# A change to a kernel

A Trainium2 kernel in Tile. Each change is traced through the code before it is run; then its result is given, and at the end why.

## The inputs

From the reference program:

~~~python
D_MODEL = 1024
BATCH = 1
SEQ = 512
DEPTH = 2
HEAD_DIM = 64
D_MIX = D_MODEL
N_HEADS_FOX = D_MIX // (2 * HEAD_DIM)
N_HEADS_DIL = D_MIX // (2 * HEAD_DIM)
D_FOX = N_HEADS_FOX * HEAD_DIM
D_DIL = N_HEADS_DIL * HEAD_DIM
N_IN = 4 * D_FOX + N_HEADS_FOX + 4 * D_DIL
PLE_DIM = 256
ROPE_THETA = 500000.0
ROPE_DIM = HEAD_DIM // 4
DILATED_PATTERNS = ((128, 1), (512, 4), (2048, 16))
BLOCK = 128
EPS = 1e-6
NEG = -1e30
FORGET_BIAS_INIT = 3.0
kernel_name = "fox_dilated_hybrid_heads"
_drawn_inputs = setup_inputs
def setup_inputs(seed: int = 0) -> dict:
    key = jax.random.key(seed)
    ks = jax.random.split(key, 12)
    f32 = jnp.float32
    x = jax.random.normal(ks[0], (BATCH, SEQ, D_MODEL), f32)
    p = jax.random.normal(ks[1], (DEPTH, BATCH, SEQ, PLE_DIM), f32)
    positions = jnp.broadcast_to(jnp.arange(SEQ, dtype=jnp.int32), (BATCH, SEQ))
    norm_g = 1.0 + 0.05 * jax.random.normal(ks[2], (DEPTH, D_MODEL), f32)
    w_in = jax.random.normal(ks[3], (DEPTH, D_MODEL, N_IN), f32) * D_MODEL ** -0.5
    b_f = FORGET_BIAS_INIT + 0.1 * jax.random.normal(ks[4], (DEPTH, N_HEADS_FOX), f32)
    qk_norm_g = 1.0 + 0.05 * jax.random.normal(ks[5], (DEPTH, 4, HEAD_DIM), f32)
    w_out = jax.random.normal(ks[6], (DEPTH, D_MIX, D_MODEL), f32) * D_MIX ** -0.5
    w_ple = jax.random.normal(ks[7], (DEPTH, PLE_DIM, D_MODEL), f32) * PLE_DIM ** -0.5
    ple_norm_g = 1.0 + 0.05 * jax.random.normal(ks[8], (DEPTH, D_MODEL), f32)
    w_ple_gate = jax.random.normal(ks[9], (DEPTH, D_MODEL, D_MODEL), f32) * D_MODEL ** -0.5
    return {"x": x, "p": p, "positions": positions, "norm_g": norm_g, "w_in": w_in,
            "b_f": b_f, "qk_norm_g": qk_norm_g, "w_out": w_out, "w_ple": w_ple,
            "ple_norm_g": ple_norm_g, "w_ple_gate": w_ple_gate}
def setup_inputs(seed=0):
    import zlib
    import numpy as np
    out = dict(_drawn_inputs(seed))
    spreads = {}
    factors = {'norm_g': 3.386, 'b_f': 57.072, 'qk_norm_g': 5.062, 'ple_norm_g': 15.858}
    for name, (base, spread) in spreads.items():
        noise = np.random.default_rng([zlib.crc32(name.encode()), seed]).standard_normal(out[name].shape)
        drawn = base * np.exp(spread * noise) if base else spread * noise
        out[name] = __import__('jax').numpy.asarray(drawn.astype(out[name].dtype))
    for name, factor in factors.items():
        out[name] = (out[name] * factor).astype(out[name].dtype)
    return out
~~~

## The kernel

This version passes the check below.

~~~python
import math
from contextlib import ExitStack
import numpy as np
import concourse.bass as bass
import concourse.tile as tile
from concourse import mybir
F32 = mybir.dt.float32
F32R = mybir.dt.float32r
I32 = mybir.dt.int32
AF = mybir.ActivationFunctionType
ALU = mybir.AluOpType
AX = mybir.AxisListType
PSUM = bass.MemoryType.PSUM
P = 128
S = 512
D = 1024
DEPTH = 2
NK = D // P
NT = S // P
NPAIR = 8
NDIL = 4
HD = 64
EPS = 1e-6
BIG = 1e30
QW = 384
QW0 = 392
SLOT = 3 * QW0
NSLOT = 5
NRAW = 3
WARM = 9
PZ = 2
ON_POOL = ()
C2S, C3A, C3B, CG = 5, 1, 7, 5
LATE = 0
PA, PB, PC = 0, 1, 2
HALF_PI = float(np.float32(math.pi / 2))
PI_SAFE = 3.1415925
def two_pi_parts():
    parts, rest = [], 2.0 * math.pi
    for _ in range(5):
        e = math.floor(math.log2(rest))
        q = 2.0 ** (e - 4)
        c = math.floor(rest / q) * q
        parts.append(c)
        rest -= c
    parts.append(float(np.float32(rest)))
    return parts
def constants():
    i = np.arange(P)[:, None]
    j = np.arange(P)[None, :]
    ident = (i == j).astype(np.float32)
    causal = np.where(j <= i, 0.0, BIG)
    blocks = []
    for b in (3, 2, 1, 0):
        dist = b * P + i - j
        c = (dist <= 128).astype(int) + (dist % 4 == 0) + (dist % 16 == 0)
        c = np.where(dist >= 0, c, 0)
        blocks.append(np.where(c > 0, -np.log(np.maximum(c, 1)), BIG))
    md = np.concatenate(blocks, axis=1)
    return np.ascontiguousarray(
        np.concatenate([ident, causal, md], axis=1).astype(np.float32))
NCST = 2 * P + S
INV_FREQ = (1.0, 0.1939227432012558, 0.03760603070259094, 0.007292664609849453,
            0.0014142135623842478, 0.00027424818836152554, 5.3182957344688475e-05,
            1.0313385246263351e-05)
class InOrder:
    def __init__(self, tc, eng):
        self.tc, self.eng = tc, eng
    def matmul(self, *a, **k):
        return self.tc.keep_in_program_order(self.eng.matmul(*a, **k))
    def transpose(self, *a, **k):
        return self.tc.keep_in_program_order(self.eng.transpose(*a, **k))
class Weights:
    def __init__(self, nc, wp, rp, specs):
        self.nc, self.wp, self.rp, self.specs = nc, wp, rp, specs
        self.n_dma = self.n_conv = 0
        self.raw = {}
        self.tiles = {}
        self.own = {}
        self.at = (0, 0)
        self.by_slice = 0
        self.slots = []
        self.freed = set()
    def load(self):
        i = self.n_dma
        if i >= len(self.specs) or i - self.n_conv >= NRAW:
            return False
        name, src = self.specs[i]
        n = src.shape[1] * src.shape[2]
        r = self.rp.tile([P, SLOT], F32, tag="raw", name="raw")
        self.nc.sync.dma_start(r[:, :n].rearrange("p (a b) -> p a b", a=src.shape[1]), src)
        self.raw[i] = (r, n)
        self.n_dma += 1
        return True
    def slice_load(self):
        i, k = self.at
        name, src = self.specs[i]
        m = src.shape[2]
        if k == 0:
            n = src.shape[1] * m
            self.raw[i] = (self.rp.tile([P, SLOT], F32, tag="raw", name="raw"), n)
            self.n_dma = i + 1
        self.nc.sync.dma_start(self.raw[i][0][:, k * m:(k + 1) * m], src[:, k, :])
        self.at = (i, k + 1) if k + 1 < src.shape[1] else (i + 1, 0)
    def slice_conv(self):
        i, k = self.n_conv, self.by_slice
        name, src = self.specs[i]
        a, m = src.shape[1:]
        n = a * m
        if k == 0:
            self.cur = self.slot(name, a, n)
        hi, lo = self.cur
        sl = slice(k * m, (k + 1) * m)
        self.split(hi[:, sl], lo[:, sl], self.raw[i][0][:, sl])
        self.by_slice += 1
        if self.by_slice == a:
            self.raw.pop(i)
            self.n_conv, self.by_slice = i + 1, 0
    def slot(self, name, a, n):
        hi = self.wp.tile([P, SLOT], F32R, tag="whi", name="whi")
        lo = self.wp.tile([P, SLOT], F32R, tag="wlo", name="wlo")
        self.tiles[name] = (hi[:, :n].rearrange("p (a b) -> p a b", a=a),
                            lo[:, :n].rearrange("p (a b) -> p a b", a=a))
        self.slots.append(name)
        return hi, lo
    def split(self, hi, lo, r):
        eng = self.nc.gpsimd if self.n_conv in ON_POOL else self.nc.vector
        if self.n_conv == 0 and self.by_slice < 2:
            self.first = self.nc.vector.tensor_copy(hi, r)
        else:
            self.nc.scalar.activation(hi, r, AF.Copy)
        self.lo = eng.tensor_tensor(lo, r, hi.bitcast(F32), op=ALU.subtract)
    def ready(self):
        if self.n_conv >= len(self.specs):
            return False
        if self.specs[self.n_conv][0] in self.own:
            return True
        i = len(self.slots) - NSLOT
        return i < 0 or self.slots[i] in self.freed
    def pump(self, count=1):
        for _ in range(count):
            if not self.ready():
                return
            self.conv()
    def conv(self):
        nc = self.nc
        i = self.n_conv
        while self.n_dma <= i:
            self.load()
        name, src = self.specs[i]
        r, n = self.raw.pop(i)
        a = src.shape[1]
        if name in self.own:
            for k, (hi, lo) in enumerate(zip(*self.own[name])):
                self.split(hi, lo, r[:, k * n // a:(k + 1) * n // a])
        else:
            hi, lo = self.slot(name, a, n)
            self.split(hi[:, :n], lo[:, :n], r[:, :n])
        self.n_conv += 1
        while self.load():
            pass
    def get(self, name):
        while name not in self.tiles:
            assert self.ready(), name
            self.conv()
        return self.tiles[name]
    def done(self, name):
        self.freed.add(name)
def trunk(tc, ap):
    nc = tc.nc
    V, A, G, T = nc.vector, nc.scalar, nc.gpsimd, InOrder(tc, nc.tensor)
    ctx = ExitStack()
    with ctx:
        cp = ctx.enter_context(tc.tile_pool(name="cp", bufs=1))
        wp = ctx.enter_context(tc.tile_pool(name="wp", bufs=NSLOT))
        rp = ctx.enter_context(tc.tile_pool(name="rp", bufs=NRAW))
        zp = ctx.enter_context(tc.tile_pool(name="zp", bufs=5))
        tp = ctx.enter_context(tc.tile_pool(name="tp", bufs=2))
        sp = ctx.enter_context(tc.tile_pool(name="sp", bufs=4))
        psA = ctx.enter_context(tc.tile_pool(name="psA", bufs=2, space=PSUM))
        psM = ctx.enter_context(tc.tile_pool(name="psM", bufs=2, space=PSUM))
        psS = ctx.enter_context(tc.tile_pool(name="psS", bufs=4, space=PSUM))
        dp = ctx.enter_context(tc.tile_pool(name="dp", bufs=1, space=bass.MemoryType.DRAM))
        def ptile(pool, tag):
            return pool.tile([P, S], F32, tag=tag, name=tag)
        def pair(pool, tag):
            return [ptile(pool, tag) for _ in range(2)]
        specs = []
        for l in range(DEPTH):
            for p in range(NPAIR):
                src = ap["wq0"][l] if p == 0 else ap["wq"][l, p - 1]
                for s, (k0, k1) in enumerate(((0, 3), (3, 6), (6, 8))):
                    specs.append((("q", l, p, s), src[:, k0:k1, :]))
                specs.append((("g", l, p), ap["wg"][l, p]))
            for d in range(NK):
                specs.append((("o", l, d), ap["wo"][l, d]))
            specs.append((("pt", l), ap["pT"][l]))
            for d in range(NK):
                if d % 4 == 0:
                    specs.append((("p", l, d // 4), ap["wple"][l, d // 4]))
                specs.append((("pg", l, d), ap["wpg"][l, d]))
        W = Weights(nc, wp, rp, specs)
        X = [cp.tile([P, NK, S], F32R, name=f"X{i}") for i in range(2)]
        Y = [cp.tile([P, NK, S], F32R, name=f"Y{i}") for i in range(2)]
        U = [cp.tile([P, S], F32, name=f"U{i}") for i in range(NK)]
        cst = cp.tile([P, NCST], F32, name="cst")
        ident = cst[:, 0:P]
        causal = cst[:, P:2 * P]
        mask_dil = cst[:, 2 * P:]
        tri = cp.tile([P, 4 * P], F32R, name="tri")
        lf = cp.tile([P, NT, 40], F32R, name="lf")
        invf = cp.tile([P, 8], F32, name="invf")
        gn = cp.tile([P, DEPTH, NK], F32, name="gn")
        gp = cp.tile([P, DEPTH, NK], F32, name="gp")
        gq = cp.tile([P, DEPTH, 4], F32, name="gq")
        gr = cp.tile([P, DEPTH, 2, 16], F32, name="gr")
        bf = cp.tile([P, DEPTH, 8], F32, name="bf")
        posi = cp.tile([P, NT], I32, name="posi")
        cosT = cp.tile([P, NT, 8], F32, name="cosT")
        sinT = cp.tile([P, NT, 8], F32, name="sinT")
        nsinT = cp.tile([P, NT, 8], F32, name="nsinT")
        Cg = cp.tile([P, NT, 4, 16], F32, name="Cg")
        Sg = cp.tile([P, NT, 4, 16], F32, name="Sg")
        mhalf = cp.tile([P, 1], F32, name="mhalf")
        ones1 = cp.tile([P, 1], F32, name="ones1")
        acc = cp.tile([P, S], F32, name="acc")
        Rh = cp.tile([P, S], F32, name="Rh")
        V2 = [cp.tile([P, NT, 2, P], F32R, name=f"V2{i}") for i in range(2)]
        QQ = [cp.tile([P, S], F32R, name=f"QQ{i}") for i in range(2)]
        KK = [cp.tile([P, S], F32R, name=f"KK{i}") for i in range(2)]
        MF = cp.tile([P, 20, P], F32, name="MF")
        PT = [cp.tile([P, 13, P], F32R, name=f"PT{i}") for i in range(2)]
        for l in range(DEPTH):
            W.own[("pt", l)] = (QQ, KK)
        fx = cp.tile([P, NT, 8], F32, name="fx")
        hs = dp.tile([NK, P, S], F32, name="hs")
        cd = dp.tile([8, S], F32, name="cd")
        ang = cp.tile([P, NT, 8], F32, name="ang")
        quarter = cp.tile([P, 1], F32, name="quarter")
        def rope_angles():
            pf = sp.tile([P, NT], F32, tag="pf", name="pf", bufs=1)
            G.tensor_copy(pf, posi)
            G.tensor_tensor(ang, pf[:, :, None].to_broadcast([P, NT, 8]),
                            invf[:, None, :].to_broadcast([P, NT, 8]), op=ALU.mult)
            magic = 1.5 * 2.0 ** 23
            two_pi = float(np.float32(2.0 * math.pi))
            kk, pr = sinT, cosT
            for parts in (two_pi_parts(), (two_pi, 2.0 * math.pi - two_pi)):
                G.tensor_scalar(kk, ang, 1.0 / (2.0 * math.pi), magic, op0=ALU.mult, op1=ALU.add)
                G.tensor_scalar(kk, kk, magic, 1.0, op0=ALU.subtract, op1=ALU.mult)
                for c in parts:
                    G.tensor_scalar(pr, kk, c, 1.0, op0=ALU.mult, op1=ALU.mult)
                    G.tensor_tensor(ang, ang, pr, op=ALU.subtract)
            G.tensor_scalar(ang, ang, PI_SAFE, -PI_SAFE, op0=ALU.min, op1=ALU.max)
            G.memset(quarter, HALF_PI)
        xs = ap["xT"]
        warm = QQ[0]
        V.memset(warm[:, :P].bitcast(F32), 0.0)
        V.memset(ones1, 0.0)
        wps = ptile(psM, "psM")
        A.activation(mhalf, ones1, AF.Exp)
        for i in range(WARM):
            T.matmul(wps, warm[:, :P], warm[:, None, :P].to_broadcast([P, NT, P]), start=True,
                     stop=True)
        A.dma_start(gn, ap["gn"])
        A.dma_start(posi, ap["pos"])
        for d in range(NK):
            nc.sync.dma_start(U[d], xs[d])
            if d < 6:
                W.slice_load()
        for i, v in enumerate(INV_FREQ):
            G.memset(invf[:, i:i + 1], v)
        rope_angles()
        V.memset(mhalf, -0.5)
        V.memset(ones1, 1.0)
        G.memset(tri[:, P:].bitcast(F32), 1.0)
        G.memset(lf.bitcast(F32), 0.0)
        def small_loads():
            for dst, name in ((cst, "cst"), (gp, "gp"), (gq, "gq")):
                nc.sync.dma_start(dst, ap[name])
            for l in range(DEPTH):
                a = ap["qkg"]
                nc.sync.dma_start(gr[:, l], bass.AP(tensor=a.tensor, offset=a.offset + (l * 4 + 2) * HD,
                                              ap=[[0, P], [HD, 2], [1, 16]]))
                a = ap["bf"]
                nc.sync.dma_start(bf[:, l], bass.AP(tensor=a.tensor, offset=a.offset + l * 8,
                                              ap=[[0, P], [1, 8]]))
        def scale_columns():
            V.scalar_tensor_tensor(tri[:, 0:P], causal, 1.0, ident, op0=ALU.min,
                                   op1=ALU.add)
            for l in range(DEPTH):
                for kind in (2, 3):
                    for b in (0, 64):
                        G.memset(gq[b:b + 16, l, kind:kind + 1], 1.0)
                for kind in (0, 2):
                    G.tensor_scalar(gq[:, l, kind:kind + 1], gq[:, l, kind:kind + 1], -0.125, 1.0,
                                    op0=ALU.mult, op1=ALU.mult)
        def rope_base(after):
            with tc.issue_after(after.ins):
                A.activation(sinT, ang, AF.Sin)
                A.activation(cosT, ang, AF.Abs)
                A.activation(cosT, cosT, AF.Sin, scale=-1.0, bias=quarter)
            V.tensor_scalar(nsinT, sinT, -1.0, None, op0=ALU.mult)
        def rope_tables(l):
            for kind in range(2):
                for half in range(2):
                    def out(tab):
                        return tab[:, :, kind * 2:kind * 2 + 2, half * 8:half * 8 + 8]
                    def b(t8):
                        return t8[:, :, None, :].to_broadcast([P, NT, 2, 8])
                    def g(h):
                        return gr[:, l, kind, h * 8:h * 8 + 8][:, None, None, :].to_broadcast(
                            [P, NT, 2, 8])
                    V.tensor_tensor(out(Cg), b(cosT), g(half), op=ALU.mult)
                    V.tensor_tensor(out(Sg), b(nsinT if half == 0 else sinT), g(1 - half),
                                    op=ALU.mult)
        last = {}
        def behind(*engines):
            st = ExitStack()
            for e in engines:
                st.enter_context(tc.issue_after(last[e].ins))
            return st
        def square_acc(h, d, E=V):
            if d == 0:
                A.activation(acc, h, AF.Square)
            else:
                sq = tp.tile([P, S], F32, tag="sqh", name="sqh")
                done = A.activation(sq, h, AF.Square)
                E.tensor_tensor(acc, acc, sq, op=ALU.add)
                return done
        def split_gh(dst, h, g, d):
            hi, lo = dst
            A.activation(hi[:, d], h, AF.Copy, scale=g)
            V.scalar_tensor_tensor(lo[:, d], h, g, hi[:, d].bitcast(F32), op0=ALU.mult,
                                   op1=ALU.subtract)
        def finish_stats(pool, tag):
            ps = ptile(pool, tag)
            for t in range(NT):
                T.matmul(ps[:, t:t + 1], acc[:, t * P:(t + 1) * P], ones1, start=True, stop=True)
            m = sp.tile([P, NT], F32, tag="m", name="m")
            r = sp.tile([P, NT], F32, tag="r", name="r")
            E = sp.tile([P, NT], F32, tag="E", name="E")
            rh = sp.tile([P, NT], F32, tag="rh", name="rh")
            V.tensor_scalar(m, ps[:, :NT], 1.0 / D, EPS, op0=ALU.mult, op1=ALU.add)
            G.tensor_tensor(r, m, mhalf.to_broadcast([P, NT]), op=ALU.pow)
            V.tensor_scalar(E, m, EPS, None, op0=ALU.mult)
            V.tensor_scalar(rh, r, 0.5, None, op0=ALU.mult)
            return r, E, rh
        def replicate(rh, pool, tag):
            ps = ptile(pool, tag)
            for t in range(NT):
                T.transpose(ps[:, t * P:(t + 1) * P], rh[:, t:t + 1].to_broadcast([P, P]), ident)
            A.activation(Rh, ps, AF.Copy)
        def mm3(out, lh, ll, rh_, rl, first, last):
            T.matmul(out, lh, rh_, start=first, stop=False)
            T.matmul(out, lh, rl, start=False, stop=False)
            T.matmul(out, ll, rh_, start=False, stop=last)
        def proj(l, p, t, u, ps, k0, k1):
            w = QW0 if p == 0 else QW
            for k in range(k0, k1):
                s, kk = min(k // 3, 2), k - 3 * min(k // 3, 2)
                wh, wl = W.get(("q", l, p, s))
                tk = slice(t * P, (t + 1) * P)
                mm3(ps[:, :w], u[0][:, k, tk], u[1][:, k, tk], wh[:, kk, :], wl[:, kk, :],
                    k == 0, k == NK - 1)
                if t == NT - 1 and k in (2, 5, 7):
                    W.done(("q", l, p, s))
        def evac_proj_a(l, p, t, ps, st):
            if p == 0:
                sq = U[t][:, :2 * P].rearrange("p (h d) -> p h d", h=4)
            else:
                sq = tp.tile([P, 4, HD], F32, tag="sq", name="sq", bufs=1)
            A.activation(sq, ps[:, :2 * P].rearrange("p (h d) -> p h d", h=4), AF.Square)
            ms = sp.tile([P, 4], F32, tag="ms", name="ms")
            V.tensor_reduce(ms, sq, axis=AX.X, op=ALU.add)
            V.tensor_scalar(ms, ms, 1.0 / HD, st["E"][:, t:t + 1], op0=ALU.mult, op1=ALU.add)
            f = sp.tile([P, 4], F32, tag="f", name="f")
            G.tensor_tensor(f, ms, mhalf.to_broadcast([P, 4]), op=ALU.pow)
            if p == 0:
                V.scalar_tensor_tensor(fx[:, t], ps[:, QW:QW0], st["r"][:, t:t + 1], bf[:, l],
                                       op0=ALU.mult, op1=ALU.add)
            v2 = V2[p % 2]
            vps = ps[:, 2 * P:QW].rearrange("p (h d) -> p h d", h=2)
            last["A"] = A.activation(v2[:, t, :, 0:HD], vps, AF.Copy, scale=st["r"][:, t:t + 1])
            V.scalar_tensor_tensor(v2[:, t, :, HD:P], vps, st["r"][:, t:t + 1],
                                   v2[:, t, :, 0:HD].bitcast(F32), op0=ALU.mult, op1=ALU.subtract)
            return f
        def evac_proj_b(l, p, t, ps, f):
            z = zp.tile([P, 4, HD], F32, tag="z", name="z")
            last["V"] = V.tensor_tensor(z, ps[:, :2 * P].rearrange("p (h d) -> p h d", h=4),
                                        f[:, :, None].to_broadcast([P, 4, HD]), op=ALU.mult)
            if p < NDIL:
                E = V if t == NT - 1 or p == 0 else G
                tm = sp.tile([P, 4, 16], F32, tag="tm", name="tm", bufs=1)
                E.tensor_tensor(tm[:, :, 0:8], z[:, :, 8:16], Sg[:, t, :, 0:8], op=ALU.mult)
                E.tensor_tensor(tm[:, :, 8:16], z[:, :, 0:8], Sg[:, t, :, 8:16], op=ALU.mult)
                E.tensor_tensor(z[:, :, 0:16], z[:, :, 0:16], Cg[:, t], op=ALU.mult)
                done = E.tensor_tensor(z[:, :, 0:16], z[:, :, 0:16], tm, op=ALU.add)
                if E is V:
                    last["V"] = done
            return z
        def gate_mm(l, p, u, ps, k0, k1):
            wh, wl = W.get(("g", l, p))
            for k in range(k0, k1):
                mm3(ps, wh[:, k, :], wl[:, k, :], u[0][:, k], u[1][:, k], k == 0, k == NK - 1)
            if k1 == NK:
                W.done(("g", l, p))
        def gate_evac(p, ps):
            gt = U[5 + p % 2]
            th = tp.tile([P, S], F32, tag="sqh", name="sqh")
            last["V"] = V.tensor_tensor(gt, ps, Rh, op=ALU.mult)
            return (lambda: A.activation(th, gt, AF.Tanh)), lambda: V.scalar_tensor_tensor(gt, th, 1.0, gt, op0=ALU.add, op1=ALU.mult)
        def log_forget(l):
            t = [sp.tile([P, NT, 8], F32, tag=f"lf{i}", name=f"lf{i}", bufs=1) for i in range(4)]
            y, w, lw, e = t
            V.tensor_scalar(y, fx, -1.0, None, op0=ALU.mult)
            V.tensor_tensor(y, y, fx, op=ALU.max)
            A.activation(y, y, AF.Exp, scale=-1.0)
            V.tensor_scalar(w, y, 1.0, None, op0=ALU.add)
            A.activation(lw, w, AF.Ln)
            V.tensor_scalar(e, w, 1.0, None, op0=ALU.subtract)
            V.tensor_tensor(e, y, e, op=ALU.subtract)
            V.reciprocal(w, w)
            V.tensor_tensor(e, e, w, op=ALU.mult)
            V.tensor_tensor(lw, lw, e, op=ALU.add)
            V.scalar_tensor_tensor(fx, fx, 0.0, lw, op0=ALU.min, op1=ALU.subtract)
            A.activation(lf[:, :, 0:8], fx, AF.Copy)
            V.tensor_tensor(lf[:, :, 32:40], fx, lf[:, :, 0:8].bitcast(F32), op=ALU.subtract)
        def cumulate():
            ps = ptile(psM, "psM")
            for t in range(NT):
                n = (NT - t) * P
                T.matmul(ps[0:40, S - n:], lf[:, t], tri[:, :n], start=(t == 0),
                         stop=(t == NT - 1))
            c = tp.tile([8, S], F32, tag="ob", name="c")
            A.activation(c, ps[32:40], AF.Copy)
            V.tensor_tensor(c, ps[0:8], c, op=ALU.add)
            nc.sync.dma_start(cd, c)
        HALF = (slice(0, 64), slice(64, P))
        def fox_mask(j, qt):
            x0 = 7 + 3 * qt if j == 0 else 12 - 4 * qt
            return MF[:, x0:x0 + qt + 1].rearrange("p a b -> p (a b)")
        def bias_rows(a):
            for qt in range(NT):
                for j in range(2):
                    h = 2 * (a - NDIL) + j
                    n = (qt + 1) * P
                    nc.sync.dma_start(fox_mask(j, qt), cd[h:h + 1, :n].to_broadcast([P, n]))
        def bias_causal():
            for x in (MF[:, 7:20:4], MF[:, 3:13:3]):
                last["V"] = V.tensor_tensor(x, x, causal[:, None, :].to_broadcast([P, NT, P]), op=ALU.add)
        def flip(dst, src):
            for h in range(2):
                T.transpose(dst[h], src[HALF[h]], ident[HALF[h], HALF[h]])
        def att_z(z):
            ps = pair(psM, "psM")
            for t in range(NT):
                for c in (0, 2):
                    o = (c // 2 * NT + t) * 64
                    flip([x[:, o:o + 64] for x in ps],
                         z[t][:, c:c + 2].rearrange("p h d -> p (h d)"))
            return ps
        def att_qk(l, a, ps):
            kinds = (2, 3) if a < NDIL else (0, 1)
            g = gq[:, l, kinds[0]:kinds[0] + 1]
            hi, lo = (x.rearrange("p (t h c) -> p h t c", h=2, t=NT) for x in QQ)
            for h in range(2):
                src = ps[h][:, :256].rearrange("p (t c) -> p t c", t=NT)
                A.activation(hi[:, h], src, AF.Copy, scale=g)
                V.scalar_tensor_tensor(lo[:, h], src, g, hi[:, h].bitcast(F32), op0=ALU.mult,
                                       op1=ALU.subtract)
            g = gq[:, l, kinds[1]:kinds[1] + 1]
            hi, lo = (x.rearrange("p (h c) -> p h c", h=2) for x in KK)
            for h in range(2):
                src = ps[h][:, 256:]
                A.activation(hi[:, h], src, AF.Copy, scale=g)
                V.scalar_tensor_tensor(lo[:, h], src, g, hi[:, h].bitcast(F32), op0=ALU.mult,
                                       op1=ALU.subtract)
        def keys(x, j, nt):
            return x.rearrange("p (h t c) -> p t h c", h=2, t=NT)[HALF[j], :nt]
        def pseg(j, qt):
            if qt == 3:
                return U[3 * j][:, :]
            if qt == 2:
                return U[3 * j + 1][:, :384]
            if qt == 1:
                return U[2][:, 256 * j:256 * j + 256]
            return U[3 * j + 1][:, 384:512]
        def att_s(a):
            fox = a >= NDIL
            b3, b2, pm = pair(psS, "psS"), pair(psS, "psS"), pair(psM, "psM")
            tiles = {}
            for qt in (3, 2, 1, 0):
                n = (qt + 1) * P
                for j in range(2):
                    tiles[(j, qt)] = (pm[j][:, 256:384], pm[j][:, :256], b2[j][:, :384], b3[j])[qt]
                for i, (x, y) in enumerate(((0, 0), (0, 1), (1, 0))):
                    for j in range(2):
                        T.matmul(tiles[(j, qt)], QQ[x][HALF[j], qt * P:(qt + 1) * P],
                                 keys(KK[y], j, qt + 1), start=i == 0, stop=i == 2)
            for qt in (3, 2, 1, 0):
                n = (qt + 1) * P
                for j in range(2):
                    seg = pseg(j, qt)
                    mx = sp.tile([P, 1], F32, tag="mx", name="mx", bufs=8)
                    sm = sp.tile([P, 1], F32, tag="sm", name="sm", bufs=8)
                    mask = fox_mask(j, qt) if fox else mask_dil[:, S - n:]
                    V.tensor_tensor_reduce(seg, tiles[(j, qt)][:, :n], mask, 1.0, 3e38,
                                           ALU.add, ALU.min, mx)
                    last["A"] = A.activation(seg, seg, AF.Exp, bias=mx, scale=-1.0,
                                             accum_out=sm)
                    last["V"] = V.reciprocal(sm, sm)
                    G.tensor_scalar(seg, seg, sm, 1.0, op0=ALU.mult, op1=ALU.mult)
        KOFF = (1, 5, 8, 10)
        def att_blocks():
            return [[pseg(j, qt)[:, kt * P:(kt + 1) * P] for kt in range(NT)
                     for qt in range(kt, NT)] for j in range(2)]
        def att_tp(banks):
            for j, blocks in enumerate(att_blocks()):
                for i in range(8):
                    flip([x[:, i * 64:i * 64 + 64] for x in banks[j]], blocks[i])
        def att_tp2(b0):
            for j, blocks in enumerate(att_blocks()):
                for i in range(2):
                    T.transpose(b0[:, (2 * j + i) * P:(2 * j + i + 1) * P], blocks[i + 8], ident)
        def halve(hi, lo, src):
            last["A"] = A.activation(hi, src, AF.Copy)
            last["V"] = V.tensor_tensor(lo, src, hi.bitcast(F32), op=ALU.subtract)
        def att_pt2(b0, j=None, pt=PT):
            jj = range(2) if j is None else range(j, j + 1)
            for x0, x1 in ((jj[0], jj[-1] + 1),):
                src = b0[:, 2 * P * x0:2 * P * x1].rearrange("p (a b) -> p a b", b=P)
                halve(*[x[:, 9 + 2 * x0:9 + 2 * x1] for x in pt], src)
        def att_pt(j, banks, pt=PT):
            for h in range(2):
                halve(*[x[:, 1:9, HALF[h]] for x in pt],
                      banks[j][h].rearrange("p (a c) -> p a c", a=8))
        def att_pv(a, j, pt=PT, pool=psS, tag="psS"):
            ps = ptile(pool, tag)
            v2 = V2[a % 2]
            for i in range(2):
                for kt in range(NT):
                    if kt < 2:
                        rhs = pt[i][:, KOFF[kt]:KOFF[kt] + NT - kt]
                    elif kt == 2:
                        rhs = pt[i][:, 8:10 + 2 * j:1 + 2 * j]
                    else:
                        rhs = pt[i][:, 10 + 2 * j]
                    T.matmul(ps[:, kt * P:], v2[:, kt, j], rhs, start=(kt == 0 and i == 0),
                             stop=(kt == NT - 1 and i == 1))
            b = slice(64 * j, 64 * j + 64)
            tm = tp.tile([HD, S], F32, tag="ob", name="ob")
            last["A"] = A.activation(tm, ps[64:128], AF.Copy)
            last["V"] = V.tensor_tensor(U[7][b], ps[0:64], tm, op=ALU.add)
        def att_o(a, dst):
            V.tensor_tensor(U[7], U[7], U[5 + a % 2], op=ALU.mult)
            last["A"] = A.activation(dst[0][:, a], U[7], AF.Copy)
            last["V"] = V.tensor_tensor(dst[1][:, a], U[7], dst[0][:, a].bitcast(F32),
                                        op=ALU.subtract)
        gh, oo = X, Y
        stats0 = None
        def four():
            return pair(psA, "psA") + pair(psM, "psM")
        first = four()
        for d in range(NK):
            if d == 0:
                W.slice_conv()
                with tc.issue_after(W.first.ins):
                    split_gh(gh, U[d], gn[:, 0, d:d + 1], d)
            else:
                split_gh(gh, U[d], gn[:, 0, d:d + 1], d)
                W.slice_conv()
            if d == 2:
                W.slice_load()
                W.slice_load()
                small_loads()
            tail = square_acc(U[d], d)
            if d == NK - 1:
                while W.load():
                    pass
                W.pump(PZ)
                stats0 = finish_stats(psS, "psS")
                rope_base(tail)
                rope_tables(0)
            if d < 3:
                wh, wl = (x[:, d * QW0:(d + 1) * QW0] for x in W.cur)
                for i in range(3):
                    for t in range(NT):
                        T.matmul(first[t][:, :QW0], gh[i % 2][:, d, t * P:(t + 1) * P],
                                 wl if i == 2 else wh, start=d == 0 and i == 0, stop=False)
            if d == 2:
                W.done(("q", 0, 0, 0))
            for t in range(NT if d > 2 else 0):
                proj(0, 0, t, gh, first[t], d, d + 1)
        for l in range(DEPTH):
            u = gh
            st = {}
            zs = {}
            cur = {}
            def pj(p, t, k0=0, k1=NK):
                if k0 == 0:
                    cur[t] = ptile(psA, "psA")
                proj(l, p, t, u, cur[t], k0, k1)
            def ev(p, t):
                f = evac_proj_a(l, p, t, cur[t], st)
                zs[(p, t)] = evac_proj_b(l, p, t, cur[t], f)
            dps = {}
            def part(d, k0, k1, ps=None):
                if k0 == 0:
                    dps[d] = ptile(psA, "psA") if ps is None else ps
                wh, wl = W.get(("o", l, d))
                for k in range(k0, k1):
                    mm3(dps[d], wh[:, k, :], wl[:, k, :], oo[0][:, k], oo[1][:, k], k == 0,
                        k == NK - 1)
                if k1 == NK:
                    W.done(("o", l, d))
            def zt(p):
                return [zs[(p, t)] for t in range(NT)]
            if l > 0:
                first = four()
                for t in (2, 3, 0, 1):
                    proj(l, 0, t, u, first[t], 0, NK - 1)
                stats0 = finish_stats(psS, "psS")
                for t in range(NT):
                    proj(l, 0, t, u, first[t], NK - 1, NK)
            st["r"], st["E"], rh = stats0
            W.pump(PA)
            W.pump(PB)
            fs = {}
            for t in range(NT + 1):
                if t < NT:
                    cur[t] = first[t]
                    fs[t] = evac_proj_a(l, 0, t, cur[t], st)
                if t > 0:
                    zs[(0, t - 1)] = evac_proj_b(l, 0, t - 1, cur[t - 1], fs[t - 1])
                if t == 1:
                    W.pump(PC)
            gps = ptile(psS, "psS")
            gate_mm(l, 0, u, gps, 0, NK)
            replicate(rh, psS, "psS")
            if l == 0:
                scale_columns()
            tanh, rest = gate_evac(0, gps)
            tanh()
            for p in range(1, NPAIR):
                a, b = p - 1, p - 2
                if p == 1:
                    pj(p, 0)
                    pj(p, 1)
                    with behind("A", "V"):
                        log_forget(l)
                    ev(p, 0)
                    with behind("V"):
                        rest()
                    att_qk(l, 0, att_z(zt(0)))
                    W.pump(2)
                else:
                    pj(p, 0, 0, 6)
                    att_pv(b, 0)
                    att_pt(1, tps)
                    pj(p, 0, 6, NK)
                    pj(p, 1, 0, 3)
                    att_pv(b, 1)
                    pj(p, 1, 3, NK)
                    ev(p, 0)
                    with behind("A", "V"):
                        W.pump()
                    att_o(b, oo)
                ev(p, 1)
                if p > 1:
                    with behind("A", "V"):
                        W.pump()
                if a >= NDIL:
                    with behind("V"):
                        bias_causal()
                pj(p, 2)
                ev(p, 2)
                att_s(a)
                if NDIL <= p < NPAIR and a >= NDIL:
                    bias_rows(p)
                pj(p, 3)
                ev(p, 3)
                if p == NDIL:
                    cumulate()
                    bias_rows(p)
                gps = ptile(psA, "psA")
                gate_mm(l, p, u, gps, 0, NK)
                with behind("A", "V"):
                    W.pump()
                tps = [pair(psS, "psS") for _ in range(2)]
                att_tp(tps)
                pqk = att_z(zt(p))
                tpb = ptile(psA, "psA")
                att_tp2(tpb)
                tanh, rest = gate_evac(p, gps)
                att_pt(0, tps)
                with behind("A"):
                    tanh()
                att_pt2(tpb)
                with behind("A", "V"):
                    W.pump()
                last["V"] = W.lo
                att_qk(l, p, pqk)
                with behind("V"):
                    rest()
            a, b = NPAIR - 1, NPAIR - 2
            part(0, 0, 5)
            att_pv(b, 0)
            att_pt(1, tps)
            with behind("A", "V"):
                W.pump()
            last["V"] = W.lo
            with behind("V"):
                bias_causal()
            part(0, 5, 6)
            part(1, 0, 3)
            att_pv(b, 1)
            part(1, 3, 5)
            att_o(b, oo)
            att_s(a)
            with behind("A", "V"):
                W.pump()
            PT1 = [x.rearrange("p k s -> p (k s)")[:, :13 * P].rearrange("p (a b) -> p a b", a=13)
                   for x in u]
            part(1, 5, 6)
            W.pump()
            part(0, 6, 7)
            part(1, 6, 7)
            part(2, 0, 5, ptile(psS, "psS"))
            W.pump()
            tps = [pair(psM, "psM"), pair(psS, "psS")]
            tpb = ptile(psS, "psS")
            att_tp(tps)
            att_tp2(tpb)
            part(2, 5, 7)
            att_pt(0, tps)
            att_pt2(tpb, 0)
            att_pt(1, tps, PT1)
            att_pt2(tpb, 1, PT1)
            att_pv(a, 0, PT, psM, "psM")
            att_pv(a, 1, PT1)
            W.pump()
            part(3, 0, 7, ptile(psS, "psS"))
            att_o(a, oo)
            src = xs if l == 0 else hs
            for d in range(NK):
                nc.sync.dma_start(U[d], src[d])
            pg = X if gh is X else Y
            for d in range(NK):
                part(d, 7 if d < 4 else 0, NK, ptile(psS, "psS") if d > 5 else None)
                V.tensor_tensor(U[d], U[d], dps[d], op=ALU.add)
                split_gh(pg, U[d], gp[:, l, d:d + 1], d)
                square_acc(U[d], d)
                W.pump()
            nxt = Y if gh is X else X
            gps = {}
            pps = {}
            def pgate(d, k0, k1, c=slice(0, S)):
                if d not in gps or c.start > 0:
                    gps[d] = ptile(psM, "psM") if d == 2 else ptile(psA, "psA")
                wh, wl = W.get(("pg", l, d))
                for k in range(k0, k1):
                    mm3(gps[d][:, c], wh[:, k, :], wl[:, k, :], pg[0][:, k, c], pg[1][:, k, c],
                        k == 0, k == NK - 1)
                if k1 == NK and c.stop == S:
                    W.done(("pg", l, d))
            def gated_a(d, c):
                th = tp.tile([P, S], F32, tag="sqh", name="sqh")
                last["V"] = V.tensor_tensor(th[:, c], gps[d][:, c], Rh[:, c], op=ALU.mult)
                A.activation(th[:, c], th[:, c], AF.Tanh)
                return th
            def gated_b(d, c, th):
                V.scalar_tensor_tensor(th[:, c], th[:, c], 1.0, pps[d][:, c], op0=ALU.add,
                                       op1=ALU.mult)
                V.scalar_tensor_tensor(U[d][:, c], th[:, c], 0.5, U[d][:, c], op0=ALU.mult,
                                       op1=ALU.add)
            def gated(d, c):
                gated_b(d, c, gated_a(d, c))
            def ple(d, n=slice(0, S)):
                pps[d] = ptile(psS, "psS")
                wh, wl = W.get(("p", l, d // 4))
                for k in range(2):
                    c = slice((d % 4) * P, (d % 4 + 1) * P)
                    mm3(pps[d][:, n], wh[:, k, c], wl[:, k, c], QQ[k][:, n], KK[k][:, n], k == 0,
                        k == 1)
                if d % 4 == 3 and n.stop == S:
                    W.done(("p", l, d // 4))
            for d in range(NK):
                if d == 0:
                    ple(0)
                    pgate(0, 0, NK - 1)
                    ple(1)
                    pgate(1, 0, NK - 1)
                    pgate(0, NK - 1, NK)
                    _, _, rh = finish_stats(psM, "psM")
                    pgate(1, NK - 1, NK)
                    ple(2)
                    replicate(rh, psM, "psM")
                    ple(3)
                elif d > 1:
                    end = l == DEPTH - 1 and d == NK - 1
                    if d > 3 and not end:
                        ple(d)
                    if not end:
                        pgate(d, 0, NK)
                if l < DEPTH - 1:
                    gated(d, slice(0, S))
                    nc.sync.dma_start(hs[d], U[d])
                    split_gh(nxt, U[d], gn[:, l + 1, d:d + 1], d)
                    square_acc(U[d], d)
                elif d < NK - 1:
                    gated(d, slice(0, S))
                    nc.sync.dma_start(ap["out"][d], U[d])
                else:
                    halves = (slice(0, 256), slice(256, S))
                    ths = []
                    for c in halves:
                        pgate(d, 0, NK, c)
                        ths.append(gated_a(d, c))
                    for c, th in zip(halves, ths):
                        ple(d, c)
                        gated_b(d, c, th)
                        nc.sync.dma_start(ap["out"][d][:, c], U[d][:, c])
                with behind(*("V" if d == 0 else "")):
                    W.pump()
                if d == 2 and l + 1 < DEPTH:
                    with behind("V"):
                        rope_tables(l + 1)
            gh, oo = nxt, pg
def layout(inputs):
    f = {k: np.asarray(v) for k, v in inputs.items()}
    c = np.ascontiguousarray
    w = f["w_in"].reshape(DEPTH, NK, P, -1)
    w = w.transpose(0, 2, 1, 3)
    offs = {"q": (0, 2056), "k": (512, 2568), "v": (1024, 3080), "g": (1536, 3592)}
    def cols(kind, p):
        o = offs[kind][1] + p * P if p < NDIL else offs[kind][0] + (p - NDIL) * P
        return w[..., o:o + P]
    wq = [np.concatenate([cols("q", p), cols("k", p), cols("v", p)], axis=-1) for p in range(NPAIR)]
    wq0 = np.concatenate([wq[0], w[..., 2048:2056]], axis=-1)
    def tiles(a):
        L, K, N = a.shape
        return c(a.reshape(L, K // P, P, N // P, P).transpose(0, 3, 2, 1, 4))
    g = f["qk_norm_g"]
    return {
        "xT": c(f["x"].reshape(S, D).T.reshape(NK, P, S)),
        "pT": c(f["p"].reshape(DEPTH, S, 2, P).transpose(0, 3, 2, 1)),
        "pos": c(f["positions"].reshape(NT, P).T),
        "gn": c(f["norm_g"].reshape(DEPTH, NK, P).transpose(2, 0, 1)),
        "gp": c(f["ple_norm_g"].reshape(DEPTH, NK, P).transpose(2, 0, 1)),
        "gq": c(np.concatenate([g, g], axis=-1).transpose(2, 0, 1)),
        "qkg": c(g),
        "bf": c(f["b_f"]),
        "wq0": c(wq0),
        "wq": c(np.stack(wq[1:], axis=1)),
        "wg": c(np.stack([cols("g", p) for p in range(NPAIR)], axis=1)),
        "wo": tiles(np.concatenate([f["w_out"][:, 512:], f["w_out"][:, :512]], axis=1)),
        "wpg": tiles(f["w_ple_gate"]),
        "wple": c(f["w_ple"].reshape(DEPTH, 2, P, 2, 512).transpose(0, 3, 2, 1, 4)),
        "cst": constants(),
    }
def kernel(**inputs):
    import concourse.bacc as _bacc
    import concourse.tile as _tile
    from concourse import mybir as _mybir
    from concourse.bass_utils import run_bass_kernel_spmd as _run
    nc = _bacc.Bacc("TRN2", target_bir_lowering=False, num_devices=1)
    arrays, ap = {}, {}
    for name, a in layout(inputs).items():
        arrays[f"in_{name}_dram"] = a
        ap[name] = nc.dram_tensor(f"in_{name}_dram", a.shape, _mybir.dt.from_np(a.dtype),
                                  kind="ExternalInput").ap()
    ap["out"] = nc.dram_tensor("out_0_dram", (NK, P, S), F32, kind="ExternalOutput").ap()
    with _tile.TileContext(nc) as tc:
        trunk(tc, ap)
    r = _run(nc, [arrays], core_ids=[0])
    got = r.results[0]["out_0_dram"]
    return np.ascontiguousarray(got.reshape(D, S).T).reshape(1, S, D)
~~~

## The check

Each version is built for the chip and then run in the instruction-level simulator with its race detector on. The run must end, and the outputs must be finite and agree with the reference within bounds. A version can fail by a data race, a semaphore race, a deadlock, NaN or inf, wrong values, a read of memory that it has not written, or a refusal by the build. The simulator fills memory that was never written with NaN and refuses most reads of bytes that still belong to an earlier tile. Tile gives a tile its slot at its first write; tiles of one tag take their slots in the order in which the code first writes them, while other ready work may be reordered; a deadlock over slots is found when the kernel is built.

## Change 1, to the kernel above

~~~diff
--- before.py
+++ after.py
@@ -28,6 +28,7 @@
 NSLOT = 5
 NRAW = 3
 WARM = 9
+EARLY = 4
 PZ = 2
 ON_POOL = ()
 C2S, C3A, C3B, CG = 5, 1, 7, 5
@@ -452,13 +453,19 @@
         def flip(dst, src):
             for h in range(2):
                 T.transpose(dst[h], src[HALF[h]], ident[HALF[h], HALF[h]])
-        def att_z(z):
+        def z_blocks(z):
             ps = pair(psM, "psM")
+            blocks = []
             for t in range(NT):
                 for c in (0, 2):
                     o = (c // 2 * NT + t) * 64
-                    flip([x[:, o:o + 64] for x in ps],
-                         z[t][:, c:c + 2].rearrange("p h d -> p (h d)"))
+                    blocks.append(([x[:, o:o + 64] for x in ps],
+                                   z[t][:, c:c + 2].rearrange("p h d -> p (h d)")))
+            return ps, blocks
+        def att_z(z):
+            ps, blocks = z_blocks(z)
+            for d, s in blocks:
+                flip(d, s)
             return ps
         def att_qk(l, a, ps):
             kinds = (2, 3) if a < NDIL else (0, 1)
@@ -515,14 +522,20 @@
         def att_blocks():
             return [[pseg(j, qt)[:, kt * P:(kt + 1) * P] for kt in range(NT)
                      for qt in range(kt, NT)] for j in range(2)]
-        def att_tp(banks):
+        def att_tp(banks, b0, more=()):
+            a, b = [], []
             for j, blocks in enumerate(att_blocks()):
-                for i in range(8):
-                    flip([x[:, i * 64:i * 64 + 64] for x in banks[j]], blocks[i])
-        def att_tp2(b0):
-            for j, blocks in enumerate(att_blocks()):
-                for i in range(2):
-                    T.transpose(b0[:, (2 * j + i) * P:(2 * j + i + 1) * P], blocks[i + 8], ident)
+                a += [([x[:, i * 64:i * 64 + 64] for x in banks[j]], blocks[i]) for i in range(8)]
+                b += [([b0[:, n * P + h * 64:n * P + h * 64 + 64] for h in range(2)], blocks[8 + i])
+                      for i, n in enumerate((2 * j, 2 * j + 1))]
+            a += more
+            order = a + b, a[:EARLY] + b + a[EARLY:]
+            for n, both in enumerate(zip(*order)):
+                for h, (d, s) in enumerate(both):
+                    T.transpose(d[h], s[HALF[h]], ident[HALF[h], HALF[h]])
+                if n == EARLY + len(b) - 1:
+                    seen = sp.tile([P, 1], F32, tag="seen", name="seen")
+                    A.activation(seen, b0[:, P - 1:P], AF.Copy)
         def halve(hi, lo, src):
             last["A"] = A.activation(hi, src, AF.Copy)
             last["V"] = V.tensor_tensor(lo, src, hi.bitcast(F32), op=ALU.subtract)
@@ -688,10 +701,9 @@
                 with behind("A", "V"):
                     W.pump()
                 tps = [pair(psS, "psS") for _ in range(2)]
-                att_tp(tps)
-                pqk = att_z(zt(p))
+                pqk, blocks = z_blocks(zt(p))
                 tpb = ptile(psA, "psA")
-                att_tp2(tpb)
+                att_tp(tps, tpb, blocks)
                 tanh, rest = gate_evac(p, gps)
                 att_pt(0, tps)
                 with behind("A"):
@@ -730,8 +742,7 @@
             W.pump()
             tps = [pair(psM, "psM"), pair(psS, "psS")]
             tpb = ptile(psS, "psS")
-            att_tp(tps)
-            att_tp2(tpb)
+            att_tp(tps, tpb)
             part(2, 5, 7)
             att_pt(0, tps)
             att_pt2(tpb, 0)
~~~

### Trace

1. The hunks in order.
- `EARLY = 4`: a new constant.
- `z_blocks`: allocates the `psM` pair and returns 8 (destination pair, `z` source) blocks; `att_z` flips them as before.
- `att_tp(banks, b0, more)`: lists `a` (16 blocks, plus 8 from `more`) and `b` (4 blocks into `b0`). Half h=0 runs in order `a + b`, half h=1 in order `a[:4] + b + a[4:]`. The full-height transposes into `b0` become pairs of 64-row transposes. A new `seen` tile in pool `sp` takes a ScalarE read of `b0[:, 127:128]`.
- Main loop: `pqk` (psM), `tpb` (psA) and `tps` (4 psS) are written in one interleaved stream.
- Tail: `att_tp(tps, tpb)` with `tps` on psM and psS and `tpb` on psS.

2. Are values and shapes kept? Before, `T.transpose(b0[:, n*P:(n+1)*P], block, ident)` wrote out[k, q] for 128 values of q. Now half h reads `s[HALF[h]]`, shape [64, 128], and writes [128, 64] to columns `n*P + h*64` onward: out[k, n*128 + 64h + q'] = block[64h + q', k]. That is the same layout. With n = 2j + i, n takes 0..3 and columns 0..511 are covered. Both orders are permutations of the same list, so each block gets both halves exactly once. `ident[HALF[h], HALF[h]]` starts on the same partition as the source, as in `flip`. The values are unchanged.

3. The main-loop sequence, len(a) = 24, len(b) = 4, 28 steps, listed as (h0 block, h1 block).
- n=0..3: (a0,a0) to (a3,a3).
- n=4..7: (a4,b0), (a5,b1), (a6,b2), (a7,b3); then the `seen` read, since 4 + 4 - 1 = 7.
- n=8..23: (a_n, a_{n-4}).
- n=24..27: (b0,a20) to (b3,a23).
For `a` blocks, h0 always lands in tile `x[0]` of a pair and h1 in `x[1]`, two live tiles and so two banks. Only `b0` receives both row tiles: rows 64..127 at n=4..7, rows 0..63 at n=24..27. In the tail len(a) = 16, so the h0 writes into `b0` fall at n=16..19.

4. Are the two row tiles' writes into the bank of `b0` ordered? The Trainium skill, PSUM — Partial Sum Buffer, states that different row tiles cannot access one bank at the same time and that software must synchronise them. Tile gives two TensorE instructions queue order only, which does not cover this case. Distance in the stream is therefore not taken as an order; the candidate chain is PE (h1 writes) → ScalarE `seen` → PE (h0 writes).
- First link: `A.activation(seen, b0[:, P - 1:P], AF.Copy)` reads column 127, written by b0 h1 (columns 64..127) at n=4. Tile serialises any same-bank pair of two engines within a tensor, so the read also waits for b1, b2, b3 h1 (columns 192..255, 320..383, 448..511), the last issued at n=7, just before it.
- Second link: the h0 write at n=24 (columns 0..63) does not overlap column 127, but it is a TensorE write in the bank ScalarE read, within the same tensor. The same bank rule makes it wait for the activation's completion.
- The later h0 writes at n=25..27 follow it through `keep_in_program_order`. The Trainium skill, TensorE: Matmul & The Clock Gate, states that matmuls start and end in program order, so they too begin after all h1 writes into `b0` have completed.
The `seen` line closes this in both calls; in the tail the read at n=7 precedes n=16.

5. Does `seen` read written bytes? Column 127 of `tpb`, all 128 partitions, is written at n=4 by the transpose of block 8 of head 0, rows 64..127, output [128, 64] fp32. It is `tpb`'s own data, finite probabilities. ScalarE may read PSUM, fp32 and aligned. `seen` is [128, 1], written and never read; tag "seen" has 4 slots of a few bytes, each released after its single write, so the growth is small.

6. Does a row-tile clash arise across slot reuse? `tpb` in psA: order of psA tiles in a trip p ≥ 2 is cur0, cur1, cur2, cur3, gps, tpb, with 2 slots. `tpb` takes cur3's slot, released after the `ev(p, 3)` reads on ScalarE and VectorE, which waited for cur3's matmuls. The `tps` and `pqk` tiles take slots whose earlier tiles (`att_s` scores) were read by VectorE before release. Every reuse passes through a cross-engine wait.

7. Can the earlier first write of `tpb` deadlock, main loop? First writes now come at: tps[0][0], tps[0][1] at n=0, `tpb` at n=4, tps[1][0] at n=8, tps[1][1] at n=12, pqk[0] at n=16, pqk[1] at n=20. psS tag order equals allocation order. The four psS slots are held by b3 and b2 of `att_s`, whose readers `tensor_tensor_reduce` are traced earlier and need nothing later. The psM slots are held by `pm` or, at p = 4, the `cumulate` tile, all read before this point in the trace. cur3's readers do not depend on any transpose here. ScalarE's `seen` waits on transposes n ≤ 7, whose sources `seg` come from Exp activations and GpSimd scaling traced earlier; the PE stall at n=24 waits only on `seen`. Were a later ScalarE instruction placed ahead of `seen`, it would have to depend on n ≥ 24 to close a cycle; the scheduler orders by dependencies, and `att_pt2`'s read of `tpb` depends on those writes and so comes behind `seen`. No cycle forms.

8. Tail slots. psS order: `att_s` b3 (2), b2 (2), then dps[2], then allocated tps[1][0], tps[1][1], tpb. First writes now come as tpb (n=4), tps[1][0] (n=8), tps[1][1] (n=12). Live together: dps[2], tpb, tps[1][0], tps[1][1], which is 4 of 4 slots, the same set as before in another order. All three take slots freed by `att_s` tiles, which need nothing later. Afterwards `att_pv(a, 1)` and dps[3] need two slots, freed by `att_pt(1, ...)` and `att_pt2(tpb, 1, ...)`, traced before them. The count holds.

9. Written-bits. Transposes into different columns of one bank do not accumulate, so clearing bits is harmless. The open accumulations dps[0], dps[1] (psA) and dps[2] (psS) are separate live tiles in their own banks. Readers `att_pt`, `att_pt2` and `att_qk` are traced after all 28 (or 20) steps, so every column they read is written. The removed `att_tp2` carried no explicit waits; `last` is not touched by the new activation.

10. Weighing. No fault follows from the printed lines. The riskiest new access is the pair of row-tile writes into `b0`'s single bank; it is closed by `A.activation(seen, b0[:, P - 1:P], AF.Copy)`, placed after the last h1 write and before the first h0 write, through Tile's same-bank serialisation. The remaining risk is that this ordering covers only column 127 rather than the bank, which would surface as a bank conflict. The forecast is a pass.

Verdict before the run: it passes the check (chance of passing: 77 in 100).

### Result

The version passed the check.

## Why change 1 passed

A near version failed with a data race:

~~~text
PsumBankConflict: PSUM bank conflict (core 0): PE WRITE(psA_898) and the earlier PE WRITE(psA_898) both use PSUM bank 1, partitions 0-31, and nothing orders them: the earlier instruction is PE instruction #343 and engine PE is only synchronized with PE instructions through #273. PSUM collision: two Tensor Engine matmuls from different row tiles (stationary operands at SBUF partitions 64 and 0, tiling mode 64x128) write the same PSUM bank quadrant (partitions 0-127 and 0-127) without ordering. The PE array runs different row tiles of one tiling mode concurrently; on trn2 this is NRT error 1004 (PSUM_COLLISION) at 4 or more fp32 columns per matmul and silently wrong sums at 1-2 columns.
[cut]
~~~

From that version to this one (the hunks that bear on the fault; one other is left out):

~~~diff
--- before.py
+++ after.py
@@ -453,16 +454,5 @@
             for h in range(2):
                 T.transpose(dst[h], src[HALF[h]], ident[HALF[h], HALF[h]])
-        def flip_all(blocks, b0):
-            rest = [(b0[:, n * P:(n + 1) * P], x[i + 8])
-                    for n, (x, i) in enumerate((x, i) for x in att_blocks() for i in range(2))]
-            order = [[], []]
-            for h in range(2):
-                a = [(d[h], s) for d, s in blocks]
-                b = [(d[:, 64 * h:64 * h + 64], s) for d, s in rest]
-                order[h] = a[:3] + b + a[3:] if h else a + b
-            for both in zip(*order):
-                for h, (d, s) in enumerate(both):
-                    T.transpose(d, s[HALF[h]], ident[HALF[h], HALF[h]])
-        def att_z(z, b0=None):
+        def z_blocks(z):
             ps = pair(psM, "psM")
             blocks = []
@@ -472,9 +462,9 @@
                     blocks.append(([x[:, o:o + 64] for x in ps],
                                    z[t][:, c:c + 2].rearrange("p h d -> p (h d)")))
-            if b0 is not None:
-                flip_all(blocks, b0)
-            else:
-                for d, s in blocks:
-                    flip(d, s)
+            return ps, blocks
+        def att_z(z):
+            ps, blocks = z_blocks(z)
+            for d, s in blocks:
+                flip(d, s)
             return ps
         def att_qk(l, a, ps):
@@ -533,13 +523,18 @@
             return [[pseg(j, qt)[:, kt * P:(kt + 1) * P] for kt in range(NT)
                      for qt in range(kt, NT)] for j in range(2)]
-        def att_tp(banks, b0=None):
+        def att_tp(banks, b0, more=()):
+            a, b = [], []
             for j, blocks in enumerate(att_blocks()):
-                todo = [([x[:, i * 64:i * 64 + 64] for x in banks[j]], blocks[i])
-                        for i in range(8)]
-                if j == 1 and b0 is not None:
-                    flip_all(todo, b0)
-                else:
-                    for d, s in todo:
-                        flip(d, s)
+                a += [([x[:, i * 64:i * 64 + 64] for x in banks[j]], blocks[i]) for i in range(8)]
+                b += [([b0[:, n * P + h * 64:n * P + h * 64 + 64] for h in range(2)], blocks[8 + i])
+                      for i, n in enumerate((2 * j, 2 * j + 1))]
+            a += more
+            order = a + b, a[:EARLY] + b + a[EARLY:]
+            for n, both in enumerate(zip(*order)):
+                for h, (d, s) in enumerate(both):
+                    T.transpose(d[h], s[HALF[h]], ident[HALF[h], HALF[h]])
+                if n == EARLY + len(b) - 1:
+                    seen = sp.tile([P, 1], F32, tag="seen", name="seen")
+                    A.activation(seen, b0[:, P - 1:P], AF.Copy)
         def halve(hi, lo, src):
             last["A"] = A.activation(hi, src, AF.Copy)
@@ -707,7 +702,7 @@
                     W.pump()
                 tps = [pair(psS, "psS") for _ in range(2)]
-                att_tp(tps)
+                pqk, blocks = z_blocks(zt(p))
                 tpb = ptile(psA, "psA")
-                pqk = att_z(zt(p), tpb)
+                att_tp(tps, tpb, blocks)
                 tanh, rest = gate_evac(p, gps)
                 att_pt(0, tps)
~~~

The riskiest place is `b0`. The kernel before the change wrote it with full-height `T.transpose(..., blocks[i + 8], ident)`, one row tile. Now it takes 64-row halves from two row tiles into one bank. The rule comes from the Trainium skill, PSUM — Partial Sum Buffer: different row tiles may not access one bank at once, and software must synchronise them. The message agrees.

The near version's `flip_all` relied on distance alone. Under `pqk = att_z(zt(p), tpb)` its 12 steps put the `HALF[1]` writes into `tpb` at steps 3..6 and the `HALF[0]` writes at steps 8..11, with no other engine touching the bank between them. The message reports two PE writes of `psA_898`, from partitions 64 and 0, #343 unordered: such a pair in `tpb`, the only `psA` tile written from 64-row operands.

This version adds `A.activation(seen, b0[:, P - 1:P], AF.Copy)` after step 7, the last `HALF[1]` write. Tile serialises same-bank accesses of two engines within a tensor, so ScalarE waits for steps 4..7 and the first `HALF[0]` write (step 24; step 16 in the tail) waits for ScalarE. All other blocks send their halves to the two tiles of a `pair`, separate banks.

This order without `seen` is not run; nor is the chip.

The trace in hindsight. The forecast was right. Step 4 decided it: the chain from the `HALF[1]` writes through `seen` to the `HALF[0]` writes. The counts of steps 3, 7 and 8 recount correctly (28 and 20 steps; `b0` written at 4..7 and at 24..27 or 16..19).

Step 6 is false in one case: "earlier tiles (`att_s` scores) were read by VectorE". At p = 4 one `pqk` slot follows the `cumulate` tile, read by ScalarE and VectorE. Step 7 corrects this, and the cross-engine wait still holds.

Step 4 rested on Tile ordering by bank, which no printed line shows. The pass settles step 10's doubt about column 127 for the checker only, and confirms that the slot orders build without deadlock.

To carry over. When a full-height transpose is split into 64-row halves, check whether both row tiles write one PSUM tile. If they do, look for a wait through another engine or an explicit drain between the last write of one half and the first of the other, since spacing in the TensorE queue orders nothing here.
